# A change to a kernel

A Trainium2 kernel in raw Bass. Each change is traced through the code before it is run; then its result is given, and at the end why.

## The inputs

From the reference program:

~~~python
D_MODEL = 1024
BATCH = 1
SEQ = 256
DEPTH = 2
N_BRANCH = 4
HEAD_DIM = 64
BRANCH_WIDTH = D_MODEL // N_BRANCH
N_HEADS = BRANCH_WIDTH // HEAD_DIM
NORM_EPS = 1e-6
RW_DECAY_LORA = 64
RW_AAA_LORA = 64
RW_GATE_LORA = 128
RW_DECAY_SCALE = 0.606531
RW_LN_EPS = 64e-5
SB_BLOCK = 128
RET_CHUNK = 128
RET_GN_EPS = 1e-5
ROPE_BASE = 10000.0
CONV_WIDTH = 31
CONV_LN_EPS = 1e-5
D_FF = 2816
N_EXPERTS = 8
TOP_K = 2
D_FF_EXPERT = 1408
MOE_BLOCK = 256
RW_IN = 3 * BRANCH_WIDTH + RW_DECAY_LORA + RW_AAA_LORA + RW_GATE_LORA
SB_IN = 3 * BRANCH_WIDTH
RET_IN = 4 * BRANCH_WIDTH
CONV_IN = 2 * BRANCH_WIDTH
N_IN = RW_IN + SB_IN + RET_IN + CONV_IN
MIX_SPLITS = [RW_IN, RW_IN + SB_IN, RW_IN + SB_IN + RET_IN]
RW_SPLITS = [BRANCH_WIDTH, 2 * BRANCH_WIDTH, 3 * BRANCH_WIDTH,
             3 * BRANCH_WIDTH + RW_DECAY_LORA, 3 * BRANCH_WIDTH + RW_DECAY_LORA + RW_AAA_LORA]
N_A_LAYERS = DEPTH // 2
N_B_LAYERS = DEPTH - N_A_LAYERS
LRU_WIDTH = D_MODEL
LRU_HEADS = 8
def setup_inputs(seed=0):
    out = dict(first_inputs(seed))
    for name, value in second_inputs(seed + 1).items():
        if name != "x":
            out[name + "_2"] = value
    return out
def setup_inputs(seed=0):
    import zlib
    import numpy as np
    out = dict(_drawn_inputs(seed))
    spreads = {}
    factors = {'rw_k_k': 3.069,
     'rw_ln_b': 8.0,
     'conv_b': 4.878,
     'conv_ln_b': 8.0,
     'a_norm_2': 5.052,
     'a_gate_b_2': 8.0,
     'kv_norm_2': 8.0,
     'k_norm_2': 8.0,
     'cmp_pos_2': 28.139,
     'cmp_b1_2': 51.428,
     'cmp_b2_2': 37.368,
     'b_norm_2': 8.0,
     'b_gate_b_2': 64.0,
     'q_norm_2': 8.0,
     'f_norm_2': 3.169}
    for name, (base, spread) in spreads.items():
        noise = np.random.default_rng([zlib.crc32(name.encode()), seed]).standard_normal(out[name].shape)
        drawn = base * np.exp(spread * noise) if base else spread * noise
        out[name] = __import__('jax').numpy.asarray(drawn.astype(out[name].dtype))
    for name, factor in factors.items():
        out[name] = (out[name] * factor).astype(out[name].dtype)
    return out
~~~

## The kernel

This version passes the check below. Parts that the changes do not touch are left out, as marked.

~~~python
from contextlib import ExitStack
import numpy as np
import concourse.bass as bass
from concourse import mybir
F32 = mybir.dt.float32
F32R = mybir.dt.float32r
I32 = mybir.dt.int32
U32 = mybir.dt.uint32
ALU = mybir.AluOpType
ACT = mybir.ActivationFunctionType
AX = mybir.AxisListType.X
P = 128
T = 256
TT = T // P
D = 1024
KT = D // P
# ... lines 17 to 37 left out
LEVELS = 7
# ... lines 39 to 47 left out
UNIT = 2048
# ... lines 49 to 66 left out
class Units:
    def __init__(self):
        self.first, self.raw, self.cols, self.slot, self.high = {}, [], [], [], []
        self.slot_before, self.high_before, self.landing, self.splits, self.split_units = [], [], [], [], []
# ... lines 71 to 106 left out
    def at(self, name, i=0):
        return self.first[name] + i
    def recurrent(self, n):
        return self.at("lru_in", n) if n < 6 else self.at("lru_last", n - 6)
# ... lines 111 to 116 left out
    place, at = {}, 0
# ... lines 118 to 121 left out
CONSTS, N_CONSTS = columns([
# ... lines 123 to 132 left out
PARAMS, N_PARAMS = columns(
# ... lines 134 to 141 left out
        at, n = CONSTS[name]
# ... lines 143 to 194 left out
        at, n = PARAMS[name]
# ... lines 196 to 232 left out
def weight_stream(a):
    units = []
# ... lines 235 to 260 left out
    for l in range(2):
        w = a["w_in"][l]
        rw, sb, ret = 1024, 1792, 2816
# ... lines 264 to 284 left out
    recurrent = np.concatenate([a["a_w_in_2"][0][:, D:], a["a_w_in_2"][0][:, :D]], 1)
# ... lines 286 to 302 left out
        self.sem, self.names, self.count = sem, names, 0
    def at(self, name, rnd=0):
        return rnd * len(self.names) + self.names.index(name) + 1
    def mark(self, ins, name, rnd=0):
# ... lines 307 to 312 left out
        self.eng, self.sem, self.count = eng, sem, 0
# ... lines 314 to 322 left out
    def run(self, ins, steps=None, name=None, rnd=0):
# ... lines 324 to 329 left out
def build(nc, stream, consts_in, params_in, x_in, out):
    units = Units()
    assert units.count == stream.shape[0]
    with ExitStack() as ctx:
        def sb(name, shape, dt=F32):
# ... lines 335 to 347 stand in the diff
        high = sb("high", [P, HIGH_FIXED, UNIT], F32R)
        consts = sb("consts", [P, N_CONSTS])
        params = sb("params", [P, N_PARAMS])
        small = sb("small", [P, 208])
        crowded = sb("crowded", [P, 1], I32)
        row_indices = sb("row_indices", [P, 2], U32)
        row_index = [row_indices[:, i:i + 1] for i in range(2)]
        rows = nc.dram_tensor("normed_rows", (T, D), F32, kind="Internal").ap()
        top_index = sb("top_index", [P, TT, 8], U32)
        with ExitStack() as shared:
            mask_parts = shared.enter_context(nc.sbuf_tensor("mask_parts", [P, 3 * P], F32R))
        glu = sb("glu", [P, 2, T])
        with ExitStack() as shared:
            def split_operand(name, shape, dt=F32R):
                return shared.enter_context(nc.sbuf_tensor(name, shape, dt))
# ... lines 363 to 372 left out
        with ExitStack() as shared:
            queries_at = 18944
            shared.enter_context(nc.sbuf_tensor("up_to_queries", [P, queries_at], F32))
# ... lines 376 to 382 left out
        def par(name, i=0, n=1, rows=slice(0, P)):
            at, _ = PARAMS[name]
            return params[rows, at + i:at + i + n]
        def w(at, *dims, rows=slice(0, P)):
            n = 1
            for d in dims:
                n *= d
            ap = work[rows, at:at + n]
            return ap if len(dims) == 1 else ap.rearrange(
                "p (a b) -> p a b" if len(dims) == 2 else "p (a b c) -> p a b c", **dict(zip("abc", dims)))
        def bank(b, n=1, rows=slice(0, P)):
            return banks[rows, b:b + n, :].rearrange("p a b -> p (a b)")
        def grid(ap, a):
            return ap.rearrange("p (a b) -> p a b", a=a)
# ... lines 397 to 403 left out
        PT, VT, BR, SIG, MX, MATS, INV = 0, 5632, 6656, 8704, 12800, 14848, 18944
# ... lines 405 to 435 left out
        result_parts = (h_hi[:, 4:8, :].rearrange("p a b -> p (a b)"), h_lo[:, 4:8, :].rearrange("p a b -> p (a b)"))
        hidden_parts = (g_hi[:, :, :].rearrange("p a (b s) -> p (a b) s", b=2),
                        g_lo[:, :, :].rearrange("p a (b s) -> p (a b) s", b=2))
        chosen, slot, gate_of = (w(WORK - 96 + 32 * i, TT, 16) for i in range(3))
        KC, EXW, HIDN, KR, KD, VSW, QR, GA, KCM, VCM = 0, 2048, 3968, 4224, 6272, 8320, 9344, 11392, 11520, 11584
        HB, KSQ, QSQ = 12288, 14336, 16896
        Y_AT, Z_IN, R_AT, GI_AT, A_AT, XR_AT, TH_AT = 0, 2048, 8192, 10240, 12288, 18944, 20992
        Q_BANK = (6, 7, 4, 5)
        def window_rows(m):
            return slice(64 * m, 64 * m + G * NC)
        def q_means(i):
            return banks[:, 6 + i, 0:32]
        x_loaded = [sem(f"x_loaded{a}") for a in range(TT)]
# ... lines 449 to 454 stand in the diff
        NORM_V = Steps(sem("norm_vector"), "diagonal0", "diagonal1")
        NORM_P = Steps(sem("norm_products"), *[f"pair{a}{q}" for a in range(TT) for q in range(KT // 2)])
# ... lines 457 to 464 left out
        RW_A = Steps(sem("rw_scalar"), "lora", "sigmoids", "norm", "exps", "rows", *[f"T{n}" for n in range(1, LEVELS)],
                     "w0", "u0", "w1", "u1", "dev")
        RW_G = Steps(sem("rw_masks"), "zeroed", *[f"M{n}" for n in range(LEVELS)])
# ... lines 468 to 483 left out
        input_hi, input_lo = sem("input_hi"), sem("input_lo")
# ... lines 485 to 507 left out
        ag_full, ag_out = sem("lru_gate_full"), sem("lru_gate_out")
# ... lines 509 to 519 left out
        Q_A = Steps(sem("q_scalar"), "input", "out0", "out1", "out2", "gates", "norm0", "out3", "norm1")
        Q_V = Steps(sem("q_vector"), "input", "input_lo", "rope0", "scale0", "scale1", "rope1")
# ... lines 522 to 532 left out
        def ffn_sum(t):
            return grid(scr[:, 2 * T * (t % 2):2 * T * (t % 2) + 2 * T], 2)
        root_rows = scr[:, 4 * T:5 * T]
# ... lines 536 to 543 stand in the diff
                return bank(1)[:, (k % 2) * P:(k % 2) * P + P]
# ... lines 545 to 551 stand in the diff
        def ffn_tile_added(n, a, c):
            after = FIRST_EXPERT[{2: "moe", 4: "f0", 6: "f1"}[n]]
# ... lines 554 to 556 left out
        def at_s(k):
            return w((HB, HB + 1024, queries_at, queries_at + 2560)[k % 4], 4, P * (TASKS[k][1] + 1))
# ... lines 559 to 562 left out
        def at_result(u):
            return grid(bank(6)[:, 2 * P * (u % 2):2 * P * (u % 2) + 2 * P], 2)
# ... lines 565 to 570 left out
        def ring_of(g):
            r = units.slot[g]
            return (ring[:, r, :] if r < RING_FIXED else more[:, r - RING_FIXED, :])[:, 0:units.cols[g]]
        def lo_of(g):
            r = units.slot[g]
            return (ring_lo[:, r, :] if r < RING_FIXED else more_lo[:, r - RING_FIXED, :])[:, 0:units.cols[g]]
        def hi_of(g):
            r = units.high[g]
            return (high[:, r, :] if r < HIGH_FIXED else more_high[:, r - HIGH_FIXED, :])[:, 0:units.cols[g]]
# ... lines 580 to 584 left out
        def _(sp):
# ... lines 586 to 594 left out
            def load(g):
# ... lines 596 to 599 left out
                sp.dma_start(ring_of(g), stream[g, :, 0:units.cols[g]]).then_inc(landed[units.slot[g]], 16)
# ... lines 601 to 614 left out
        def _(pool):
# ... lines 616 to 624 left out
            for l in range(2):
# ... lines 626 to 629 left out
                for n in range(LEVELS):
# ... lines 631 to 634 left out
                    at, _ = CONSTS["levels"]
# ... lines 636 to 654 left out
        def _(act):
            chain = Chain(act, a_chain)
            run = chain.run
            def f(out_, in_, func, **kw):
                return act.activation(out_, in_, func, **kw)
            def square(n, a, c):
                if n == 0:
                    act.wait_ge(x_loaded[a], 16)
                elif n % 2:
                    act.wait_ge(proj_added, 4 * (n // 2) + 2 * a + c + 1)
                else:
                    if n == 4 and a == 0 and c == 0:
                        act.wait_ge(moe_rows, 16 * (NE - 1))
                    act.wait_ge(ffn_added, ffn_tile_added(n, a, c))
                f(scr[:, a * D + 512 * c:a * D + 512 * c + 512], x[:, a, 512 * c:512 * c + 512], ACT.Square,
                  scale=1.0 / 32, accum_out=small[:, 2 + 2 * c + a:3 + 2 * c + a]).then_inc(norm_squares, 1)
                if c == 0:
                    act.wait_ge(norm_squares, 4 * n + 2 * a + 1)
                    if n == 0:
                        act.wait_ge(first_loaded, 32)
                    f(small[:, 6 + a:7 + a], small[:, 2 + a:3 + a], ACT.Identity,
                      bias=const("rms_eps")).then_inc(norm_offset, 1)
                elif n % 2 == 0 or a == 0:
                    root(n, a)
# ... lines 679 to 683 left out
            def norm_out(n, a, gain, pairs=range(KT // 2)):
                if n in SPLIT_NORMS:
                    for q in pairs:
                        act.wait_ge(NORM_P.sem, NORM_P.at(f"pair{a}{q if pair_alone(n, a, q) else q | 1}", n))
                        for k in (2 * q, 2 * q + 1):
                            ins = f(h_hi[:, k, a * P:a * P + P], norm_tile(n, a, k), ACT.Copy, scale=par(gain, k))
                        ins.then_inc(input_hi, 1)
                else:
                    act.wait_ge(NORM_P.sem, NORM_P.at(f"pair{a}1", n))
                    for k in range(KT // 2):
                        ins = f(hT[:, k, a * P:a * P + P], norm_tile(n, a, k), ACT.Copy, scale=par(gain, k))
                    ins.then_inc(hT_first, 1)
            def split(g):
                act.wait_ge(landed[units.slot[g]], units.landing[g])
# ... lines 698 to 703 stand in the diff
                if n in (0, 4):
                    f(small[:, 15:16], small[:, 13:14], ACT.Sqrt)
                if n in (2, 6):
                    split(first)
                    split(first + 1)
                    f(small[:, 15:16], small[:, 13:14], ACT.Sqrt)
                square(n, 0, 0)
# ... lines 711 to 725 stand in the diff
            def norm_after_project(n, gain, first):
                square(n, 0, 0)
                if n < 7:
                    split(first)
                norm_out(n, 0, gain, (0, 1))
                square(n, 0, 1)
                if n < 5:
                    split(first + 1)
                if n != 3:
                    norm_out(n, 0, gain, (2, 3))
                if n == 7:
                    split(first)
# ... lines 738 to 758 left out
            def merged_high(l, q):
                act.wait_ge(br_out, 16 * l + 12 + q + 1)
                f(m_hi[:, 2 * q:2 * q + 2, :], w(MERGED + 512 * q, 2, T), ACT.Copy).then_inc(merged_hi, 1)
# ... lines 762 to 891 left out
            def ffn_split(name):
# ... lines 893 to 899 left out
                for h in range(2):
                    for t in range(FT):
                        u = PART_UNITS * h + t
                        if h == 0 and t == 0:
                            act.wait_ge(roots_spread, SPLIT[name] + 1)
                            f(root_rows, bank(0)[:, 0:T], ACT.Copy).then_inc(roots_ready, 1)
# ... lines 906 to 910 left out
            def experts_crowded():
                base, first = units.at("moe"), FIRST_EXPERT["moe"]
                act.wait_ge(unit_lo, units.splits[base + 1])
                for g in (base, base + 1):
                    act.dma_start(ring_of(g), stream[g, :, 0:units.cols[g]]).then_inc(units_again, 16)
# ... lines 916 to 923 left out
                act.sem_inc(unit_hi, NE * PART_UNITS - 3)
# ... lines 925 to 929 left out
            def moe_inputs(e):
                if e >= NE:
                    return
                if e == 0:
                    act.wait_ge(first_taken, 1)
                    f(input_parts[0][:, 0:KT // 2, :], gathered[:, 0:KT // 2, :], ACT.Copy).then_inc(first_input_hi, 1)
                    act.wait_ge(moe_taken, 1)
                    f(input_parts[0][:, KT // 2:KT, :], gathered[:, KT // 2:KT, :], ACT.Copy).then_inc(moe_input_hi, 1)
                    return
                act.wait_ge(moe_taken, e + 1)
                f(input_parts[0], gathered, ACT.Copy).then_inc(moe_input_hi, 1)
            def moe_turned_selection(e):
# ... lines 942 to 949 left out
                f(small[:, 176 + e % 2:177 + e % 2], bank(4)[:, TT * P:TT * P + 1], ACT.Copy).then_inc(moe_slot_gate, 1)
            def moe_hidden(e, j):
# ... lines 952 to 954 left out
                f(hidden_parts[0][:, FT * (e % 2) + 2 * j:FT * (e % 2) + 2 * j + n, :],
                  grid(bank(2 + s % 2)[:, 0:n * P], n), ACT.Copy).then_inc(moe_hidden_hi, 1)
# ... lines 957 to 963 left out
            def moe_result(e):
# ... lines 965 to 979 left out
                f(result_parts[0], bank(4, 2), ACT.Copy, scale=small[:, 176 + e % 2:177 + e % 2]).then_inc(moe_result_hi, 1)
# ... lines 981 to 1011 left out
            def lru():
                run(f(small[:, 16:24], par("a_lambda", 0, KT), ACT.Abs))
                run(f(small[:, 16:24], small[:, 16:24], ACT.Exp, scale=-1.0), LR_A, "lambda")
                def evict(n):
                    act.wait_ge(unit_used, units.recurrent(n) + 1)
                    if n < 4:
                        dst = w(Z_IN, KT, T + 4)[:, 2 * n:2 * n + 2, 3:3 + T]
                        ins = f(dst, grid(banks[:, 4 + n, :], 2), ACT.Copy)
# ... lines 1020 to 1026 stand in the diff
                act.wait_ge(LR_V.sem, LR_V.at("rate"))
                for i in range(2):
                    heads = range(4 * i, 4 * i + 4)
                    for h in heads:
# ... lines 1031 to 1036 left out
                        chain.to(f(w(GI_AT + h * T, T), src[:, T:2 * T], ACT.Sigmoid, bias=par("a_gate_b", KT + h)),
                                 ag_out, h + 1)
                    for h in heads:
                        r = w(R_AT + h * T, T)
# ... lines 1041 to 1050 stand in the diff
            def keys_and_queries():
                first = units.at("kv")
                for n in range(6):
                    act.wait_ge(unit_used, first + n + 1)
                    if n < 2:
                        src = grid(banks[:, 4 + n, :], 2)
                        dst = w(KC + 1024 * n, G, T)
                        for r in range(2):
                            f(dst[0:HD, r::2, :], src[half(r), :, :], ACT.Copy)
                            ins = f(dst[HD:P, r::2, 0:T - 1], src[half(r), :, 1:T], ACT.Copy)
                    elif n < 4:
                        ins = f(w(KR + 512 * (n - 2), 512), banks[:, 4 + n, :], ACT.Copy)
# ... lines 1063 to 1065 left out
                    if n == 0:
                        act.wait_ge(Q_V.sem, Q_V.at("input"))
                        run(f(hb_hi[:, :, :], w(HB, KT, T), ACT.Copy), Q_A, "input")
                        f(mask_parts[:, 0:P], const("ident"), ACT.Copy)
                        f(mask_parts[:, P:3 * P].rearrange("p (t n) -> p t n", t=2), const("causal_add")[:, P:2 * P].unsqueeze(1).to_broadcast([P, 2, P]),
                          ACT.Copy).then_inc(mask_made, 1)
# ... lines 1072 to 1128 left out
            def at_copy(k):
# ... lines 1130 to 1136 left out
                f(at_t(k)[:, 0:n], bank(4, 2)[:, 0:n], ACT.Copy).then_inc(at_copied, 1)
            def at_store(u):
                act.wait_ge(at_out, u + 1)
                f(at_part(m_hi, u), at_result(u), ACT.Copy).then_inc(merged_hi, 1)
# ... lines 1141 to 1179 left out
        def _(pe):
            def mm(out_, lhsT, rhs, start=True, stop=True, **kw):
                return pe.matmul(out_, lhsT, rhs, start=start, stop=stop, **kw)
# ... lines 1183 to 1186 left out
            def keep_busy(b, count):
                for _ in range(count):
                    mm(bank(b)[:, 0:256], const("ones"), consts[:, CONSTS["levels"][0]:CONSTS["levels"][0] + 256])
            INPUT = (h_hi, h_lo)
            LOWER = (hb_hi, hb_lo)
            RESULT = (m_hi, m_lo)
            def split_ready(g):
                pe.wait_ge(unit_lo, units.splits[g])
            def raw_ready(g):
                pe.wait_ge(landed[units.slot[g]], units.landing[g])
            def raw_rows(g, n):
                return grid(ring_of(g), n)
            def feature_tile(out_, g, c, src=INPUT, norm=None):
# ... lines 1200 to 1205 stand in the diff
                pe.wait_ge(NORM_V.sem, NORM_V.at(f"diagonal{a}", n))
                for k in range(KT):
                    ins = mm(norm_tile(n, a, k), x[:, a, k * P:k * P + P], glu[:, a, 0:P])
                    if k % 2:
                        NORM_P.mark(ins, f"pair{a}{k // 2}", n)
            def raw_turn(n, a, c):
                pe.wait_ge(proj_added, 4 * (n // 2) + 2 * a + c + 1)
                for k in range(4 * c, 4 * c + 4):
                    ins = pe.transpose(norm_tile(n, a, k), x[:, a, k * P:k * P + P], const("ident"))
                    if k % 2:
                        NORM_P.mark(ins, f"pair{a}{k // 2}", n)
# ... lines 1217 to 1220 left out
                ins.then_inc(roots_spread, 1)
            def norm_after_ffn(n):
# ... lines 1223 to 1233 stand in the diff
            def token_tiles(g, out_):
                split_ready(g)
# ... lines 1236 to 1312 left out
            def rw_turned(l, n):
                pe.wait_ge(RW_G.sem, RW_G.at(f"M{n}", l))
# ... lines 1315 to 1561 left out
            def project_halves(r):
                def sub(a, c, i, ks=range(KT // 2)):
                    g = units.at(f"out{r}", 2 * i + c)
                    raw_ready(g)
                    for k in range(KT // 2 * i + ks[0], KT // 2 * i + ks[-1] + 1):
# ... lines 1567 to 1579 stand in the diff
                raw_turn(2 * r + 1, 0, 0)
                sub(1, 0, 1, range(2))
# ... lines 1582 to 1586 left out
            def ffn_split(name, norm):
                first, base = FIRST_EXPERT[name], units.at(name)
                for h in range(2):
                    for t in range(FT):
# ... lines 1591 to 1594 left out
                        def tile(m, ks):
                            o = banks[:, 4 + 2 * (t % 2) + m, :]
                            for k in ks:
                                if h == 0 and t == 0 and m == 0 and k % 2 == 0:
                                    pe.wait_ge(input_lo, input_part(norm, TT - 1, k // 2))
# ... lines 1600 to 1639 left out
            def experts_crowded():
                base, first = units.at("moe"), FIRST_EXPERT["moe"]
                pe.wait_ge(unit_hi, units.splits[base + 2])
# ... lines 1643 to 1745 left out
            def experts_short():
                for e in range(NE):
# ... lines 1748 to 1796 left out
                    if both < FT:
# ... lines 1798 to 1801 left out
                        for k in range(both, FT):
                            ins = out_product(k, 1)
                            if k % 2 or k == FT - 1:
                                ins.then_inc(unit_used, 1)
                last_scatter()
                keep_busy(4, 6)
            def lru():
                g_ = units.at("lru_gate")
                def columns_of(n):
                    out_ = banks[:, 4 + n if n < 4 else n - 4, :]
                    two_tiles(units.recurrent(n), out_, norm=None if n else 4).then_inc(unit_used, 1)
                def gates_of(heads):
                    for h in heads:
# ... lines 1815 to 1817 left out
                        else:
                            pe.wait_ge(ag_out, h - 3)
# ... lines 1820 to 1850 left out
            def query(q):
                pe.wait_ge(kv_out, 4 if q < 2 else 6)
                if q == 0:
                    pe.wait_ge(Q_V.sem, Q_V.at("input_lo"))
# ... lines 1855 to 1868 left out
            def gate_step(n):
# ... lines 1870 to 1874 left out
                if k == KT - 1:
                    at, _ = CONSTS["ones"]
# ... lines 1877 to 1879 left out
            def mean_step(i, n):
                if n >= 4 * TT:
                    return
                if n == 0:
                    pe.wait_ge(Q_V.sem, Q_V.at("rope0"))
# ... lines 1885 to 1890 left out
            def cmp_step(n):
# ... lines 1892 to 1896 left out
                if 0 <= g < G:
                    at, _ = CONSTS["ones"]
                    o = bank(3, rows=slice(0, NC))[:, g * HD:g * HD + HD]
# ... lines 1900 to 1903 left out
                    ins = mm(o, consts[0:1, at:at + NC], par("cmp_b2v", 0, HD, slice(0, 1)), False, True)
                    if g == G - 1:
                        KV_P.mark(ins, "v_cmp")
            def query_rot(i):
                pe.wait_ge(Q_A.sem, Q_A.at(f"out{2 * i + 1}"))
                for j in range(2):
                    ins = mm(bank(Q_BANK[2 * i + j]), const("swap"), w(QR + 1024 * i + 512 * j, 512))
# ... lines 1911 to 1916 stand in the diff
                    token_tiles(units.at("kv", 4 + c), banks[:, 4 + c, :]).then_inc(unit_used, 1)
                pe.wait_ge(KV_V.sem, KV_V.at("k_squares"))
# ... lines 1919 to 1999 left out
            def attention():
# ... lines 2001 to 2009 left out
                pe.wait_ge(Q_V.sem, Q_V.at("rope0"))
# ... lines 2011 to 2019 left out
                pe.wait_ge(Q_V.sem, Q_V.at("rope1"))
                CA_P.mark(cmp_scores(1), "scores")
                for slot in range(len(TASKS) + 4):
# ... lines 2023 to 2026 left out
                    if slot % 2 == 0 and slot >= 4:
                        at_sum(slot // 2 - 2)
# ... lines 2029 to 2034 stand in the diff
                def merged_ready(k):
# ... lines 2036 to 2040 left out
                else:
# ... lines 2042 to 2045 left out
                    keep_busy(4, 2)
# ... lines 2047 to 2049 left out
                    keep_busy(4, 3)
# ... lines 2051 to 2054 left out
                    keep_busy(4, 3)
                    pe.wait_ge(RT_V.sem, RT_V.at("flag"))
                    with pe.If(pe.value_load(crowded[0:1, 0:1], min_val=0, max_val=1) == 0):
                        experts_short()
                    with pe.Else():
                        experts_crowded()
            norm_after_ffn(4)
            lru()
            ffn_split("f0", 5)
            norm_after_ffn(6)
            keys_and_queries()
# ... lines 2066 to 2069 left out
        def _(dve):
            chain = Chain(dve, v_chain)
            run = chain.run
            tt, ts, stt = dve.tensor_tensor, dve.tensor_scalar, dve.scalar_tensor_tensor
            MUL, ADD, SUB, MAX = ALU.mult, ALU.add, ALU.subtract, ALU.max
            def bc(ap, n):
                return ap.unsqueeze(1).to_broadcast([ap.shape[0], n, ap.shape[1]])
            chain.to(dve.memset(small[:, 13:14], 0.0), glu_done, 1)
            chain.to(dve.memset(small[:, 14:15], 0.0), ffn_added, 1)
# ... lines 2079 to 2084 stand in the diff
                def low_to(u):
                    while ready[0] <= min(u, 2 * PART_UNITS - 1):
# ... lines 2087 to 2120 left out
            def norm_diagonal(n, a):
                dve.wait_ge(norm_root, 2 * n + a + 1)
                run(dve.reciprocal(small[:, a:a + 1], small[:, 8 + a:9 + a]))
                run(ts(glu[:, a, 0:P], const("ident"), small[:, a:a + 1], None, MUL), NORM_V, f"diagonal{a}", n)
            def norm_out(n, a, gain, pairs=range(KT // 2)):
                if n in SPLIT_NORMS:
                    for q in pairs:
                        dve.wait_ge(input_hi, input_part(n, a, q if pair_alone(n, a, q) else q | 1))
                        for k in (2 * q, 2 * q + 1):
                            ins = stt(h_lo[:, k, a * P:a * P + P], norm_tile(n, a, k), par(gain, k),
                                      h_hi[:, k, a * P:a * P + P].bitcast(F32), MUL, SUB)
                        ins.then_inc(input_lo, 1)
                else:
                    dve.wait_ge(NORM_P.sem, NORM_P.at(f"pair{a}3", n))
                    g = par(gain, KT // 2, KT // 2).unsqueeze(2).to_broadcast([P, KT // 2, P])
                    tt(hT[:, KT // 2:KT, a * P:a * P + P], grid(bank(5 + 2 * a), 4), g, MUL).then_inc(hT_second, 1)
            def norm_after_ffn(n, gain, first):
# ... lines 2138 to 2152 stand in the diff
                n = 2 * r + 1
                def add(a, c):
# ... lines 2155 to 2208 left out
            def rw_operands(l):
# ... lines 2210 to 2225 left out
                dve.wait_ge(RW_A.sem, RW_A.at("norm", l))
# ... lines 2227 to 2254 left out
                dve.wait_ge(RW_G.sem, RW_G.at("zeroed", l))
# ... lines 2256 to 2424 left out
            def merged_low(l, q):
                dve.wait_ge(merged_hi, 4 * l + q + 1)
                tt(m_lo[:, 2 * q:2 * q + 2, :], w(MERGED + 512 * q, 2, T), m_hi[:, 2 * q:2 * q + 2, :].bitcast(F32),
                   SUB).then_inc(merged_lo, 1)
# ... lines 2429 to 2561 left out
            def moe_take(e):
                if e >= NE:
                    return
                if e == 0:
                    half_ = KT // 2
# ... lines 2567 to 2573 left out
                gain = par("norm_ffn1", 0, KT).rearrange("p (b k) -> p b k", b=2).unsqueeze(3)
                dve.wait_ge(moe_input_lo, e)
                tt(gathered.rearrange("p (b k) s -> p b k s", b=2),
                   banks[:, 6:8, :].rearrange("p b (k s) -> p b k s", k=4),
                   gain.to_broadcast([P, 2, 4, CAP]), MUL).then_inc(moe_taken, 1)
            def moe_inputs(e):
                if e >= NE:
                    return
                if e == 0:
                    half_ = KT // 2
                    for b in range(2):
                        ks = slice(half_ * b, half_ * b + half_)
                        dve.wait_ge(moe_input_hi if b else first_input_hi, 1)
                        tt(input_parts[1][:, ks, :], gathered[:, ks, :], input_parts[0][:, ks, :].bitcast(F32),
                           SUB).then_inc(moe_input_lo if b else first_input_lo, 1)
                    return
                dve.wait_ge(moe_input_hi, e + 1)
                tt(input_parts[1], gathered, input_parts[0].bitcast(F32), SUB).then_inc(moe_input_lo, 1)
# ... lines 2592 to 2598 left out
            def moe_hidden(e, j):
# ... lines 2600 to 2603 left out
                tt(hidden_parts[1][:, at:at + n, :], grid(bank(2 + s % 2)[:, 0:n * P], n),
                   hidden_parts[0][:, at:at + n, :].bitcast(F32), SUB).then_inc(moe_hidden_lo, 1)
            def moe_result(e):
                if e == NE - 1:
                    dve.wait_ge(moe_scattered, 2 * e)
                    for c in range(2):
                        cs = slice(512 * c, 512 * c + 512)
                        dve.wait_ge(moe_result_hi, NE + c)
                        stt(result_parts[1][:, cs], bank(4 + c), small[:, 176 + e % 2:177 + e % 2],
                            result_parts[0][:, cs].bitcast(F32), MUL, SUB).then_inc(moe_result_lo, 1)
# ... lines 2614 to 2617 left out
                stt(result_parts[1], bank(4, 2), small[:, 176 + e % 2:177 + e % 2], result_parts[0].bitcast(F32),
                    MUL, SUB).then_inc(moe_result_lo, 1)
# ... lines 2620 to 2669 left out
            def experts_crowded():
                base, first = units.at("moe"), FIRST_EXPERT["moe"]
                route_gates()
                for a in range(TT):
                    ts(glu[:, a, 0:P], const("ident"), small[:, a:a + 1], None, MUL).then_inc(crowd_roots, 1)
# ... lines 2675 to 2686 left out
                dve.sem_inc(unit_lo, NE * PART_UNITS - 2)
# ... lines 2688 to 2690 left out
            def lru():
# ... lines 2692 to 2710 left out
                for q in range(4):
                    low(units.recurrent(q + 3))
                    dve.wait_ge(ain_out, q + 1)
                    for i in range(TAPS2):
                        for k in range(2 * q, 2 * q + 2):
                            wk = par("a_conv_w", k * TAPS2 + i)
                            if i == 0:
                                ins = ts(xr[:, k, :], z[:, k, i:i + T], wk, par("a_conv_b", k), MUL, ADD)
                            else:
                                ins = stt(xr[:, k, :], z[:, k, i:i + T], wk, xr[:, k, :], MUL, ADD)
                        if i < TAPS2 - 1:
# ... lines 2722 to 2728 stand in the diff
                    dve.wait_ge(ag_out, 4 * i + 4)
                    run(tt(gi, gi, xr, MUL))
# ... lines 2731 to 2736 stand in the diff
                        s_ = slice(h * T, h * T + T)
                        ins = dve.tensor_tensor_scan(r2[:, s_], a[:, s_], gi[:, s_], 0.0, MUL, ADD)
# ... lines 2739 to 2741 left out
            def query_scale(i):
                dve.wait_ge(Q_A.sem, Q_A.at(f"norm{i}"))
                run(dve.reciprocal(q_scale_pair(i), q_scale_pair(i)))
                run(ts(q_scale_pair(i), q_scale_pair(i), HD ** -0.5, None, MUL), Q_V, f"scale{i}")
            def query_rope(i):
                dve.wait_ge(Q_P.sem, Q_P.at(f"rot{i}"))
                rotate(w(QR + 1024 * i, 4, T), grid(bank(Q_BANK[2 * i], 2), 4), const("cos"), const("sin"),
# ... lines 2749 to 2758 stand in the diff
                run(tt(hb_lo[:, :, :], w(HB, KT, T), hb_hi[:, :, :].bitcast(F32), SUB), Q_V, "input_lo")
                low(kv0 + 4)
                dve.wait_ge(kv_out, 2)
                for v in range(2):
                    src = w(KC + 1024 * v, G, T).rearrange("p g (n s) -> p s g n", s=CS)
                    for j in range(2):
                        pos = par("cmp_pos", 16 * v + 8 * j, 8).unsqueeze(2).unsqueeze(3).to_broadcast([P, 8, G, NC])
# ... lines 2766 to 2799 left out
            def at_low(u):
                dve.wait_ge(merged_hi, ATTENDED + u + 1)
                tt(at_part(m_lo, u), at_result(u), at_part(m_hi, u).bitcast(F32), SUB).then_inc(merged_lo, 1)
            def at_mask(k):
                g, a, b = TASKS[k]
                n = P * (a + 1)
                at, _ = CONSTS["causal_add"]
# ... lines 2807 to 2820 left out
            def at_norm(k):
# ... lines 2822 to 2829 left out
                tt(s, s, wt.unsqueeze(2).to_broadcast([P, 4, P * (a + 1)]), MUL).then_inc(at_probs, 1)
# ... lines 2831 to 2917 left out
~~~

## The check

Each version is built for the chip and then run in the instruction-level simulator with its race detector on. The run must end, and the outputs must be finite and agree with the reference within bounds. A version can fail by a data race, a semaphore race, a deadlock, NaN or inf, wrong values, a read of memory that it has not written, or a refusal by the build. The simulator fills memory that was never written with NaN and refuses most reads of bytes that still belong to an earlier tile. The race detector takes semaphore waits and drains, with what follows from them, as order. Queue order serves between TensorE's matmuls and transposes, except in the row-tile case below; on another engine it does not order a compute instruction's write after an earlier compute instruction's read, whatever the distance. It also counts as data races, when nothing orders them, two engines on one PSUM bank and 32-partition quadrant, reads included; two matmuls from different row tiles of one tiling mode into one bank and quadrant; and two Pool instructions in which different Q7 cores both read or both write the same 16 partitions, the cores being counted from each operand's start partition. A wait on an engine's compute instruction covers its earlier compute instructions. Most reads of SBUF or PSUM bytes last written under another tensor's name are refused, padding included.

## Change 1, to the kernel above

~~~diff
--- before.py
+++ after.py
@@ -335,13 +335,13 @@
             return ctx.enter_context(nc.sbuf_tensor(name, shape, dt))
         def sem(name):
             return ctx.enter_context(nc.semaphore(name))
-        sb("align", [P, 24])
         x = sb("x", [P, TT, D])
         with ExitStack() as shared:
             hT = shared.enter_context(nc.sbuf_tensor("hT", [P, KT, T], F32))
         h_parts = sb("h_parts", [P, 2, KT, T], F32R)
         h_hi, h_lo = h_parts[:, 0, :, :], h_parts[:, 1, :, :]
         scr = sb("scr", [P, 2048])
+        sb("align", [P, 24])
         with ExitStack() as shared:
             ring_lo = shared.enter_context(nc.sbuf_tensor("ring_lo", [P, RING_FIXED, UNIT], F32R))
         ring = sb("ring", [P, RING_FIXED, UNIT])
@@ -449,6 +449,7 @@
         first_loaded, tables_loaded = sem("first_loaded"), sem("tables_loaded")
         landed = [sem(f"landed{i}") for i in range(RING_FIXED + RING_MORE)]
         unit_hi, unit_lo, unit_used = sem("unit_hi"), sem("unit_lo"), sem("unit_used")
+        first_half_hi, first_half_lo = sem("first_half_hi"), sem("first_half_lo")
         stored = sem("stored")
         v_chain, a_chain = sem("v_chain"), sem("a_chain")
         norm_squares, norm_offset, norm_root = sem("norm_squares"), sem("norm_offset"), sem("norm_root")
@@ -536,8 +537,11 @@
         def sums_done(name, h, t):
             return (2 * SPLIT[name] + h) * FT + t + 1
         SPLIT_NORMS = (0, 1, 2, 4, 5, 6, 7)
-        NORM_BANKS = {0: ((0, 1, 6, 7), (2, 3, 4, 5)), 2: ((0, 1, 6, 7), (2, 3, 4, 5)), 4: ((0, 1, 4, 5), (2, 3, 6, 7))}
+        NORM_BANKS = {0: ((0, 1, 6, 7), (2, 3, 4, 5)), 2: ((0, 1, 6, 7), (2, 3, 4, 5)), 4: ((0, 1, 4, 5), (2, 3, 6, 7)),
+                      6: ((0, 1, 6, 6), (2, 3, 7, 7))}
         def pair_alone(n, a, q):
+            if n == 6 and q >= 2:
+                return False
             return n in NORM_BANKS or n % 2 and a and q >= 2
         def norm_tile(n, a, k):
             if n % 2 and n != 3 and a and k >= 6:
@@ -545,7 +549,8 @@
             if n % 2:
                 return bank(4 + 2 * a + k // 4)[:, (k % 4) * P:(k % 4) * P + P]
             if n in NORM_BANKS:
-                return bank(NORM_BANKS[n][a][k // 2])[:, (k % 2) * P:(k % 2) * P + P]
+                shared = n == 6 and k >= 6
+                return bank(NORM_BANKS[n][a][k // 2])[:, (k % 2 + 2 * shared) * P:(k % 2 + 2 * shared) * P + P]
             return bank(2 * a + k // 4)[:, (k % 4) * P:(k % 4) * P + P]
         def input_part(n, a, q):
             return 8 * SPLIT_NORMS.index(n) + 4 * a + q + 1
@@ -698,6 +703,10 @@
                 if units.high_before[g] is not None:
                     act.wait_ge(unit_used, units.high_before[g] + 1)
                 f(hi_of(g), ring_of(g), ACT.Copy).then_inc(unit_hi, 1)
+            def split_first(half_):
+                act.wait_ge(landed[units.slot[0]], units.landing[0])
+                at = slice(UNIT // 2 * half_, UNIT // 2 * half_ + UNIT // 2)
+                f(hi_of(0)[:, at], ring_of(0)[:, at], ACT.Copy).then_inc((first_half_hi, unit_hi)[half_], 1)
             def norm_after_ffn(n, gain, first):
                 if n == 0:
                     act.wait_ge(glu_done, 1)
@@ -711,15 +720,19 @@
                 square(n, 0, 1)
                 square(n, 1, 0)
                 if n in (2, 6):
-                    norm_out(n, 0, gain, (0, 1))
+                    norm_out(n, 0, gain, (0,))
                     square(n, 1, 1)
-                    norm_out(n, 0, gain, (2, 3))
+                    norm_out(n, 0, gain, (1, 2, 3))
                 else:
                     square(n, 1, 1)
                     norm_out(n, 0, gain)
                 if n == 0:
-                    split(first)
-                norm_out(n, 1, gain)
+                    split_first(0)
+                    norm_out(n, 1, gain, (0, 1))
+                    split_first(1)
+                    norm_out(n, 1, gain, (2, 3))
+                else:
+                    norm_out(n, 1, gain)
                 if n in (0, 4):
                     split(first + 1)
                 split(first + 2)
@@ -1020,7 +1033,7 @@
                     else:
                         ins = f(w(Y_AT + 512 * (n - 4), 512), banks[:, n - 4, :], ACT.Gelu_apprx_tanh)
                     chain.to(ins, ain_out, n + 1)
-                    if n < 5:
+                    if n < 4:
                         split(units.recurrent(n + 3))
                 for n in range(5):
                     evict(n)
@@ -1041,10 +1054,16 @@
                         f(w(A_AT + h * T, T), r, ACT.Exp, scale=small[:, 48 + h:49 + h])
                         ins = f(w(TH_AT + h * T, T), r, ACT.Tanh, scale=small[:, 56 + h:57 + h])
                     run(ins, LR_A, f"exps{i}")
-                    evict(5 + i)
-                    lru_root(i)
-                evict(7)
+                    if i == 0:
+                        split(units.recurrent(7))
+                        lru_root(0)
+                        evict(5)
+                    else:
+                        evict(6)
+                        evict(7)
+                        lru_root(1)
             def lru_root(i):
+                f(small[:, 15:16], small[:, 13:14], ACT.Sqrt)
                 act.wait_ge(LR_V.sem, LR_V.at(f"square{i}"))
                 v = w(TH_AT + 1024 * i, 1024)
                 run(f(v, v, ACT.Sqrt), LR_A, f"root{i}")
@@ -1200,6 +1219,8 @@
                 for k in range(KT):
                     if norm is not None and k % 2 == 0:
                         pe.wait_ge(input_lo, input_part(norm, TT - 1, k // 2))
+                    if norm == 0 and k == KT // 2:
+                        split_ready(g)
                     ins = split_mm(out_, parts_of(g, 2 * P * k + c, P), [v[:, k, :] for v in src], k == 0, k == KT - 1)
                 return ins
             def norm_turn(n, a):
@@ -1223,11 +1244,13 @@
                 for a in range(TT):
                     norm_turn(n, a)
             def two_tiles(g, out_, src=INPUT, norm=None):
-                split_ready(g)
                 if norm == 0:
                     pe.wait_ge(input_lo, input_part(0, 0, 0))
                     for _ in range(5):
                         mm(norm_tile(0, 0, 0)[:, 0:P], const("ident"), x[:, 0, 0:P])
+                    pe.wait_ge(first_half_lo, 1)
+                else:
+                    split_ready(g)
                 for j in range(2):
                     ins = feature_tile(out_[:, j * T:j * T + T], g, j * P, src, None if j else norm)
                 return ins
@@ -1567,13 +1590,12 @@
                         ins = mm(banks[:, 2 * a + c, :], w(XR_AT, KT, T)[:, k, a * P:a * P + P],
                                  raw_rows(g, 4)[:, k % 4, :], k == 0, k == KT - 1)
                     return ins
-                pe.wait_ge(ag_out, KT)
-                keep_busy(4, 3)
                 pe.wait_ge(LR_V.sem, LR_V.at("done0"))
                 for a in range(TT):
                     for c in range(2):
                         pe.wait_ge(ain_out, 5 + 2 * a + c)
                         sub(a, c, 0)
+                pe.wait_ge(ag_out, KT)
                 pe.wait_ge(LR_V.sem, LR_V.at("done1"))
                 sub(0, 0, 1).then_inc(proj_full, 1)
                 sub(0, 1, 1).then_inc(proj_full, 1)
@@ -1911,6 +1933,8 @@
                 Q_P.mark(ins, f"rot{i}")
             def keys_and_queries():
                 for n in range(4):
+                    if n == 2:
+                        pe.wait_ge(Q_V.sem, Q_V.at("input"))
                     two_tiles(units.at("kv", n), banks[:, 4 + n, :], norm=None if n else 6).then_inc(unit_used, 1)
                 for c in range(2):
                     pe.wait_ge(kv_out, c + 1)
@@ -2029,6 +2053,9 @@
                     if slot == len(TASKS) + 1:
                         pe.wait_ge(merged_lo, ATTENDED + 2 * G - 3)
                         quarter(0, 0, range(KT - 2), out3_unit)
+            pe.wait_ge(RW_G.sem, RW_G.at("zeroed", 0))
+            for _ in range(3):
+                mm(bank(2)[:, 0:256], w(MATS, P), w(MATS, 256))
             for l in range(2):
                 norm_after_ffn(2 * l)
                 mixers(l)
@@ -2079,6 +2106,14 @@
             def low(g):
                 dve.wait_ge(unit_hi, units.splits[g])
                 tt(lo_of(g), ring_of(g), hi_of(g).bitcast(F32), SUB).then_inc(unit_lo, 1)
+            def low_first(half_):
+                if half_:
+                    dve.wait_ge(unit_hi, units.splits[0])
+                else:
+                    dve.wait_ge(first_half_hi, 1)
+                at = slice(UNIT // 2 * half_, UNIT // 2 * half_ + UNIT // 2)
+                tt(lo_of(0)[:, at], ring_of(0)[:, at], hi_of(0)[:, at].bitcast(F32),
+                   SUB).then_inc((first_half_lo, unit_lo)[half_], 1)
             def ffn_split(name, next_norm=None, following=None):
                 base = units.at(name)
                 ready = [1]
@@ -2138,15 +2173,19 @@
                 if n in (0, 4):
                     norm_diagonal(n, 0)
                 if n in (2, 6):
-                    norm_out(n, 0, gain, (0, 1))
+                    norm_out(n, 0, gain, (0,))
                     norm_diagonal(n, 1)
-                    norm_out(n, 0, gain, (2, 3))
+                    norm_out(n, 0, gain, (1, 2, 3))
                 else:
                     norm_diagonal(n, 1)
                     norm_out(n, 0, gain)
                 if n == 0:
-                    low(first)
-                norm_out(n, 1, gain)
+                    low_first(0)
+                    norm_out(n, 1, gain, (0, 1))
+                    low_first(1)
+                    norm_out(n, 1, gain, (2, 3))
+                else:
+                    norm_out(n, 1, gain)
                 low(first + 1)
                 low(first + 2)
             def project_and_norm(r, gain, following=None):
@@ -2722,7 +2761,6 @@
                             run(ins)
                         else:
                             chain.to(ins, lru_conv, q + 1)
-                low(units.recurrent(7))
                 for i in range(2):
                     r2, gi, a, th, xr, y = (w(at + 1024 * i, 1024)
                                              for at in (R_AT, GI_AT, A_AT, TH_AT, XR_AT, Y_AT))
@@ -2731,6 +2769,8 @@
                     dve.wait_ge(LR_A.sem, LR_A.at(f"exps{i}"))
                     run(tt(r2, a, a, MUL))
                     run(stt(th, r2, 1.0, th, ADD, MUL), LR_V, f"square{i}")
+                    if i == 0:
+                        low(units.recurrent(7))
                     dve.wait_ge(LR_A.sem, LR_A.at(f"root{i}"))
                     run(tt(gi, gi, th, MUL))
                     for h in range(KT // 2):
@@ -2749,10 +2789,11 @@
                        w(KSQ, 4, T), 4, Q_V, f"rope{i}")
             def keys_and_queries():
                 kv0 = units.at("kv")
-                for i in range(2 * TT):
-                    a, ks = i // 2, slice(4 * (i % 2), 4 * (i % 2) + 4)
-                    g = par("b_norm", 4 * (i % 2), 4).unsqueeze(2).to_broadcast([P, 4, P])
-                    ins = tt(w(HB, KT, T)[:, ks, a * P:a * P + P], grid(bank(i), 4), g, MUL)
+                for a in range(TT):
+                    for b, k, n in ((0, 0, 2), (1, 2, 2), (2, 4, 4)):
+                        g = par("b_norm", k, n).unsqueeze(2).to_broadcast([P, n, P])
+                        ins = tt(w(HB, KT, T)[:, k:k + n, a * P:a * P + P],
+                                 grid(bank(NORM_BANKS[6][a][b])[:, 0:n * P], n), g, MUL)
                 run(ins, Q_V, "input")
                 low(kv0 + 3)
                 dve.wait_ge(Q_A.sem, Q_A.at("input"))
~~~

### Trace

1. Hunks in order.
- `sb("align", [P, 24])` moves from before `x` to after `scr`.
- Two semaphores are added: `first_half_hi`, `first_half_lo`.
- `NORM_BANKS[6]`, `pair_alone` and `norm_tile`: norm 6 uses banks 0, 1, 6 (a=0) and 2, 3, 7 (a=1).
- ACT `split_first`; `norm_after_ffn` reorders pairs for n=2, 6 and halves unit 0 for n=0.
- ACT `lru`: the split of recurrent 7 moves, as do evicts 5 and 7 and the roots; a dummy Sqrt goes to `small[:, 15:16]`.
- PE `feature_tile`/`two_tiles`: unit 0 is awaited in halves.
- PE `project_halves`: `keep_busy(4, 3)` goes, and the `ag_out` wait moves down.
- PE `keys_and_queries`: a wait on Q_V "input" before n=2.
- PE start: three matmuls from `w(MATS, ...)` into bank 2 after RW_G "zeroed".
- DVE `low_first`, the matching pair order, the moved `low(units.recurrent(7))`, and new reads of the norm 6 banks.

2. Does moving `align` break an overlay? 24 columns are 96 bytes. `x`, `hT`/`h_parts` and `scr` shift together; `ring_lo` and everything after keep their addresses. `hT` and `h_parts` still start together, since `hT` is released just before. Element alignment of 4 bytes holds. Closed.

3. Unit 0 halves, data. `split_first(0)` copies columns 0..1023 and raises `first_half_hi`; `low_first(0)` waits for 1, writes lo columns 0..1023 over the ring bytes and raises `first_half_lo`. `split_first(1)` reads ring columns 1024..2047, which the first subtraction does not touch. PE reads `parts_of(g, 2 * P * k + c, P)`: k=3, c=128 ends at 1024, so k=0..3 stay in the first half. At k=4 `split_ready(g)` waits for `unit_lo`, raised by `low_first(1)`. The second tile (j=1) follows on the same queue. `unit_hi` and `unit_lo` still rise once for unit 0, before unit 1. Closed for g=0; the call that passes norm 0 is in left-out lines, and `n` there starts with the first unit.

4. Can the halves deadlock? ACT: half 0, pairs (a=1) 0, 1, half 1, pairs 2, 3. DVE has the same order. PE at k=0 needs `input_lo` 5, k=2 needs 6, k=4 needs 7. DVE gives 5 and 6, then `unit_lo`, then 7 and 8; none of these waits for PE's projection. The norm turns precede it. No cycle.

5. The five warm matmuls into `norm_tile(0, 0, 0)` (bank 0) now run without `split_ready` in front. Is bank 0 still being read? `input_lo` >= 1 means DVE finished pair 0, and DVE had waited for `input_hi` of pair 0, so ACT was done too. Pairs 1 to 3 of a=0 are in banks 1, 6, 7. No collision.

6. Norm 6 layout. a=0: k=0,1 bank 0; k=2,3 bank 1; k=4,5 bank 6 at columns 0, 128; k=6,7 have `shared` true and land at 256, 384. The four tiles fill 512 columns exactly. Each is a complete single matmul, so a later `first_mm` clears bits, not data. For q=2 `pair_alone` is False: ACT waits for pair 3 from PE, and DVE waits for `input_hi` of pair 3, so PE, ACT and DVE take bank 6 in turn. Pairs 0 and 1 have banks to themselves. The Trainium skill counts any two engines on one bank and quadrant as a collision; here none overlap.

7. Are banks 6 and 7 free when norm 6 starts? `ffn_split` uses `banks[:, 4 + 2 * (t % 2) + m, :]` for hidden tiles. Diagonal 0 rests on `norm_root`, hence on `ffn_added` for a=0. That sum contains every hidden tile's product, so the hidden reads precede it. The reader lines are left out, but the data dependence requires them to finish first.

8. Norm 6 afterwards. DVE forms HB from (0, k 0:2), (1, k 2:4), (2, k 4:8): widths 256, 256, 512, matching step 6. PE writes kv n=0 and 1 into banks 4 and 5, not norm banks. n=2 writes bank 6, and now waits for Q_V "input", marked on the last of the six multiplies; a wait on it covers the earlier five. "input" depends only on `norm_out`, not on kv products, and ACT's n=0 step awaits the same mark. No race and no cycle.

9. Pair order for n=2, 6. ACT emits pair 0, square(1,1), pairs 1..3; DVE pair 0, diagonal 1, pairs 1..3. Diagonal 1 needs the root from square(1,1), which ACT reaches after pair 0, and pair 0 needs only diagonal 0. `input_hi`/`input_lo` counts rise in the same q order. Closed.

10. LRU splits. n=0..3 split recurrent 3..6; 7 follows exps0. DVE lows 3..6 in the conv loop, then `low(recurrent(7))` after square0. ACT's `lru_root(0)` waits for square0, raised before that low; the low needs the split, issued before that wait. So neither engine blocks the other.

11. Could PE need column 7 before gates 0..3? `recurrent` takes `lru_in` for n<6 and `lru_last` for 6, 7, and `evict` waits on `unit_used` at stream indices. The two last units therefore appear to follow `lru_gate`. Column 7 would come after the gates, whose `ag_out` lets DVE reach square0. The PE order itself is in left-out lines; the printed names support no cycle.

12. Evicts. Order 4, 5, 6, 7 is kept, so `ain_out` counts stay. DVE gets root0 before evict 5, and needs nothing from evict 5 before root0. Evicts 6 and 7 precede root1; column 6 and 7 products do not wait for root1. No cycle.

13. The dummy Sqrt writes `small[:, 15:16]`, read by nobody printed; `small[:, 13:14]` was set by DVE and awaited through `glu_done`. Between the two dummies stands a `run`, whose chaining must complete it for in-place sequences such as Abs then Exp. Closed.

14. `project_halves`: first-half products write banks 0..3, each after its `ain_out` 5..8. The removed early `ag_out` wait guarded bank 4; `raw_turn`, which writes bank 4, still comes after the moved wait. `done0` covers the four k tiles read. Closed.

15. Start matmuls. Are `w(MATS, 256)` bytes written? They are awaited through RW_G "zeroed" at round 0, a Pool mark whose memset is left out; MATS being what it clears is implied by the name and by DVE's own wait on it. Output bank 2 is next written by PE's norm turn for a=1, in queue order, and read only after NORM_P. A later write to MATS by DVE follows PE projection results, which cover these reads; Pool's masks need operands that come later still. Operands are fp32, 128 rows, 256 columns, within one bank.

16. No certain fault appears. The riskiest new access is PE's kv product into bank 6 against DVE's HB read, closed by `pe.wait_ge(Q_V.sem, Q_V.at("input"))`. The remaining doubt is the extent of the zeroed region and PE's hidden order in `lru`. The forecast is a pass.

Verdict before the run: it passes the check (chance of passing: 77 in 100).

### Result

The version passed the check. It also gave the right result on a Trainium2 chip.

## Why change 1 passed

A near version failed with a semaphore race:

~~~text
SemaphoreRace: Activation (I-2782) increments semaphore 157:input_hi from 25 to 26 and is not ordered after DVE (I-20226)'s wait for it >= 25, which can be met by DVE (I-20224) (incremented it to 25) and also by this update: on hardware the wait may pass after either.
~~~

From that version to this one (the hunks that bear on the fault; 12 others are left out):

~~~diff
--- before.py
+++ after.py
@@ -722,7 +722,4 @@
                 if n in (2, 6):
                     norm_out(n, 0, gain, (0,))
-                    square(n, 1, 1)
-                    norm_out(n, 0, gain, (1, 2, 3))
-                elif n == 4:
                     square(n, 1, 1)
                     norm_out(n, 0, gain, (1, 2, 3))
@@ -2166,15 +2170,8 @@
                     g = par(gain, KT // 2, KT // 2).unsqueeze(2).to_broadcast([P, KT // 2, P])
                     tt(hT[:, KT // 2:KT, a * P:a * P + P], grid(bank(5 + 2 * a), 4), g, MUL).then_inc(hT_second, 1)
-            def high_pair(n, gain):
-                dve.wait_ge(NORM_P.sem, NORM_P.at("pair00", n))
-                for k in range(2):
-                    ins = ts(h_hi[:, k, 0:P], norm_tile(n, 0, k), par(gain, k), None, MUL)
-                ins.then_inc(input_hi, 1)
             def norm_after_ffn(n, gain, first):
                 if n in (0, 4):
                     norm_diagonal(n, 0)
-                if n in (2, 4, 6):
-                    if n == 4:
-                        high_pair(n, gain)
+                if n in (2, 6):
                     norm_out(n, 0, gain, (0,))
                     norm_diagonal(n, 1)
~~~

Change 1 moves pair 1 of norms 2 and 6 behind `square(n, 1, 1)` on ACT and behind `norm_diagonal(n, 1)` on DVE, and a place where such a change can break is the count `input_hi`. DVE waits for `input_part(n, a, q)`, an exact position among increments, so the increments up to it must come before the later ones. Here every printed increment of `input_hi` is ACT's, in `norm_out`: `ins.then_inc(input_hi, 1)`. For n=2 and 6, both engines take pair 0, then 1, 2, 3. For n=4 the `else` keeps all pairs on ACT.

The near version moved pair 0 of norm 4 to DVE: `high_pair` ended with `ins.then_inc(input_hi, 1)`, and ACT took `(1, 2, 3)`. `input_part(4, 0, 0)` is 8*3 + 0 + 0 + 1 = 25. The message fits: DVE's I-20224 raised the count to 25, DVE's I-20226 waited for 25, and ACT's I-2782 raised it to 26. ACT's pair 1 waited on `NORM_P`, which PE raises, and nothing put its increment after DVE's wait or after I-20224's increment. On hardware, ACT's increment could come first and fill the wait in place of DVE's.

The rule comes from the message: a wait must not be satisfiable by another engine's unordered increment in place of one that it counts. The simulator pass covers the checker; the separate chip run gave the right result.

The trace in hindsight. Step 9 decided it, but only in part: it says the counts "rise in the same q order" and does not check that ACT alone increments `input_hi`.

Step 1 is inexact in "reorders pairs for n=2, 6": the pairs keep the order 0, 1, 2, 3, and only pair 1 moves behind `square(n, 1, 1)` and the second diagonal.

Step 8 is likely false in '"input" depends only on `norm_out`': DVE's `norm_after_ffn` ends with `low(first + 1)` and `low(first + 2)`, so the mark also follows those waits on `unit_hi`, hence ACT's splits; the call order on DVE is left out, so this is likely.

Steps 7, 11, 12 and 15 rested partly on left-out lines (hidden reads, PE's order in `lru`, the zeroed region), step 13 on the unseen chaining in `run`. The pass settles these for this build in the simulator. The other recounted numbers agree: 5 to 8, 256, 384, 1024.

To carry over. When norm pairs are reordered or moved between engines, check for each counted semaphore that its increments still come from one engine in the order the waits count, or are ordered after the waits they could satisfy or after the increments those waits count.
